# Two-layer transformer trunk with gated linear attention, softmax attention and gated FFN

A Trainium2 kernel in Tile, and a series of changes to it. Each change is traced through the code, then its result is given.

The kernel keeps 256 tokens as two halves of 128 partitions in `h` and runs two layers over them. Weights stream from HBM through `rawp`, and each unit is split on ScalarE and VectorE into a high and a low F32R part in `wp`, so that `mm3` and `times` build their products from three TensorE matmuls each, accumulated in the eight `acc` banks. Activations are normalised, transposed through PSUM and kept split in `Split` objects such as `uT`. Generators wrapped in `Task` interleave side work: each `tick()` counts down their yields, so the place of a write in the traced program depends on how many ticks have passed. Dependencies and slots are derived from that traced order, and `on` additionally chains the opening instructions of each engine.

## The inputs

The reference program's inputs, by name, type and shape:

~~~text
x: float32 [1, 256, 1024]
p: float32 [2, 1, 256, 256]
g_mix_pre: float32 [2, 1024]
w_in: float32 [2, 1024, 6688]
w_alpha_up: float32 [2, 2, 16, 512]
b_alpha: float32 [2, 2, 512]
g_gla_out: float32 [2, 256]
g_q_norm: float32 [2, 128]
g_k_norm: float32 [2, 128]
w_o_gla: float32 [2, 1024, 1024]
w_o_attn: float32 [2, 1024, 1024]
w_out: float32 [2, 1024, 1024]
g_mix_post: float32 [2, 1024]
g_ffn_pre: float32 [2, 1024]
w_ffn_in: float32 [2, 1024, 5632]
w_ffn_out: float32 [2, 2816, 1024]
g_ffn_post: float32 [2, 1024]
w_ple_proj: float32 [2, 256, 1024]
w_ple_gate: float32 [2, 1024, 1024]
g_ple_post: float32 [2, 1024]
~~~

## The kernel

This version passes the check below. Parts that the changes do not touch are left out, as marked.

~~~python
import math
from contextlib import ExitStack, nullcontext
from itertools import chain
import concourse.bass as bass
import concourse.tile as tile
from concourse import mybir
from concourse._compat import with_exitstack
from concourse.masks import make_identity
F32 = mybir.dt.float32
F32R = mybir.dt.float32r
BF16 = mybir.dt.bfloat16
AF = mybir.ActivationFunctionType
ALU = mybir.AluOpType
AX = mybir.AxisListType
P = 128
T = 256
D = 1024
DEPTH = 2
EPS = 1e-6
SCRATCH = 1024
AHEAD, EMPTY, EMPTY_FIRST = 400, 100, 1600
WAIT, WAIT_FIRST, WAIT_NEXT, WAIT_H, WAIT_FFN, WAIT_MIX = 6, 4, 9, 5, 4, 3
W = dict(r=5, z=6, s0=4, s=3, s1=9, o0=1, o=1, k=4, q=3, a0=1, a1=4, a2=4, a3=1, g=6)
STEPS_FIRST = "00 10 01 11 02 12 03 13".split()
STEPS = "00 01 02 10 03 11 12 13".split()
HIDDEN = 2816
NBLK = HIDDEN // 256
FFN = "uu12u34u5u67" "uo12o34o5o67" "poo12o345o67"
PLAIN, PAIRS = (4, 5, 10), (2, 6, 8)
OUT = (0, 1, 2, 3, 4, 5, 10, 6, 7, 8, 9)
WAIT_PAIR, WAIT_LAST = 9, (3, 4)
UNIT = 2112
RQ = ((0, 288), (288, 672), (672, 1056))
C_GQ, C_GK, C_GV, C_GG, C_RA = 0, 512, 1024, 2048, 3072
C_AQ, C_AK, C_GA, C_GB = 3104, 4128, 4640, 5664
@with_exitstack
def trunk_kernel(ctx: ExitStack, tc: tile.TileContext, a: dict, out: bass.AP):
    nc = tc.nc
    PSUM = bass.MemoryType.PSUM
    cp = ctx.enter_context(tc.tile_pool(name="cp", bufs=1))
    rawp = ctx.enter_context(tc.tile_pool(name="rawp", bufs=2))
    wp = ctx.enter_context(tc.tile_pool(name="wp", bufs=4))
    bigp = ctx.enter_context(tc.tile_pool(name="bigp", bufs=9))
    b4p = ctx.enter_context(tc.tile_pool(name="b4p", bufs=10))
    smp = ctx.enter_context(tc.tile_pool(name="smp", bufs=4))
    accp = ctx.enter_context(tc.tile_pool(name="accp", bufs=8, space=PSUM))
    uid = [0]
    part = ["start"]
    def nm(s):
        uid[0] += 1
        return f"{s}_{part[0]}_{uid[0]}"
    def big(dt=F32):
        return bigp.tile([P, 2048], dt, tag="big", name=nm("big"))
    def mid(dt=F32):
        return b4p.tile([P, 1024], dt, tag="mid", name=nm("mid"))
    def acc():
        return accp.tile([P, 512], F32, tag="acc", name=nm("acc"))
    def aux():
        return accp.tile([P, 512], F32, tag="acc", name=nm("aux"))
    def t512():
        return smp.tile([P, 512], F32, tag="t512", name=nm("t512"), bufs=5)
    def small(n, tag, bufs=None):
        return smp.tile([P, n], F32, tag=tag, name=nm(tag), **({"bufs": bufs} if bufs else {}))
    def mm(o, lhsT, rhs, start, stop):
        return nc.tensor.matmul(o, lhsT, rhs, start=start, stop=stop)
    def mm3(o, l, r, start, stop):
        (lh, ll), (rh, rl) = l, r
        mm(o, lh, rh, start, False)
        mm(o, lh, rl, False, False)
        mm(o, ll, rh, False, stop)
    def vmul(out, in0, in1):
        nc.vector.tensor_tensor(out=out, in0=in0, in1=in1, op=ALU.mult)
    def vsub(out, in0, in1):
        nc.vector.tensor_tensor(out=out, in0=in0, in1=in1, op=ALU.subtract)
    def split(hi, lo, src):
        nc.scalar.copy(hi, src)
        vsub(lo, src, hi.bitcast(F32))
    h = cp.tile([P, 2, D], F32, tag="h", name="h")
    line = {}
    def on(e, f, *args, **kw):
        with tc.issue_after(line[e].ins) if e in line else nullcontext():
            line[e] = f(*args, **kw)
    grow = mid()[0:1, :]
    on("dma", nc.sync.dma_start, grow, a["g_mix_pre"][0].unsqueeze(0))
    def load_x(hf):
        for j in range(2):
            c = slice(j * 512, (j + 1) * 512)
            on("dma", nc.sync.dma_start, h[:, hf, c], a["x"][0, hf * P : (hf + 1) * P, c])
    ident = cp.tile([P, P], F32, tag="ident", name="ident")
    make_identity(nc, ident)
    neghalf = cp.tile([P, 8], F32, tag="neghalf", name="neghalf")
    nc.gpsimd.memset(neghalf, -0.5)
    def unit(w, kh, c0):
        return lambda t: [
            (
                t[:, :2048].rearrange("p (k c) -> p k c", c=512),
                w[kh * 512 : (kh + 1) * 512, c0 : c0 + 512].rearrange("(k p) c -> p k c", p=P),
            )
        ]
    def unit_gate_up(w, kh, b):
        return lambda t: [
            (
                t[:, :2048].rearrange("p (k c) -> p k c", c=512)[:, :, s * 256 : (s + 1) * 256],
                w[kh * 512 : (kh + 1) * 512, s * HIDDEN + b * 256 : s * HIDDEN + (b + 1) * 256].rearrange(
                    "(k p) c -> p k c", p=P
                ),
            )
            for s in range(2)
        ]
    def unit_rows(w, n, c0=0, c1=D, parts=1):
        if parts == 2:
            return lambda t: [
                (t[:, k * (c1 - c0) : (k + 1) * (c1 - c0)], w[(2 * n + k) * P : (2 * n + k + 1) * P, c0:c1])
                for k in range(2)
            ]
        return lambda t: [
            (
                t[:, : 2 * (c1 - c0)].rearrange("p (k c) -> p k c", k=2),
                w[n * 256 : (n + 1) * 256, c0:c1].rearrange("(k p) c -> p k c", p=P),
            )
        ]
    plan = []
    for l in range(DEPTH):
        w = a["w_in"][l]
        plan += [unit_rows(w, n, C_RA, C_RA + 1056, 2 if l + n == 0 else 1) for n in range(4)]
        for c0 in (C_AK, C_GQ, C_GK, C_GV, C_GV + 512, C_GG, C_GG + 512, C_GA, C_GA + 512, C_GB, C_GB + 512):
            plan += [unit(w, kh, c0) for kh in range(2)]
        for j in range(2):
            for wo in (a["w_o_gla"][l], a["w_o_attn"][l]):
                plan += [unit(wo, kh, j * 512) for kh in range(2)]
        plan += [unit(a["w_out"][l], kh, j * 512) for kh in range(2) for j in range(2)]
        w = a["w_ffn_in"][l]
        blocks = [[unit_gate_up(w, kh, b) for kh in range(2)] for b in range(NBLK)]
        plan += blocks[0] + blocks[1]
        plains = [u for b in PLAIN for u in blocks[b]]
        pairs = [[unit(w, kh, c + b * 256) for kh in range(2) for c in (0, HIDDEN)] for b in PAIRS]
        outs = [unit_rows(a["w_ffn_out"][l], n) for n in OUT]
        for x in FFN.replace("p", ""):
            if x == "1":
                pair = pairs.pop(0)
            plan.append(plains.pop(0) if x == "u" else outs.pop(0) if x == "o" else (pair, int(x)))
        plan += outs
        plan += [unit_rows(a["w_ple_proj"][l], 0)]
        plan += [unit(a["w_ple_gate"][l], kh, j * 512) for kh in range(2) for j in range(2)]
    class Load:
        def __init__(self, make, own=None, waits=False):
            self.make, self.own, self.waits, self.raw, self.n = make, own, waits, None, 0
        def start(self):
            if self.own:
                self.raw = self.own()
            else:
                self.raw = rawp.tile([P, UNIT], F32, tag="raw", name=nm("raw"))
            return self.make(self.raw)
    class Stream:
# ... lines 155 to 174 left out
        def lent(self, tag):
            if tag == "wh":
                self.held += 1
                self.lend = False
            return wp.tile([P, UNIT], F32R, tag=tag, name=nm("lent")).bitcast(F32)
        def load(self, between=lambda: None):
            self.room += 1
            self.start(between)
        def start(self, between=lambda: None):
            while self.loads and (self.lend or not self.loads[0].waits) and (self.loads[0].own or self.room):
                x = self.loads.pop(0)
                self.room -= not x.own
                moves = x.start()
                for dst, src in moves:
                    if self.open:
                        nc.sync.dma_start(dst, src)
                    else:
                        on("dma", nc.sync.dma_start, dst, src)
                    between()
                x.n = sum(math.prod(dst.shape[1:]) for dst, _ in moves)
        def put(self, x, parts=2):
            wh = wp.tile([P, UNIT], F32R, tag="wh", name=nm("wh"))
            wl = wp.tile([P, UNIT], F32R, tag="wl", name=nm("wl"))
            self.ready.append((wh, wl))
            self.held += 1
            cuts = [slice(j * x.n // parts, (j + 1) * x.n // parts) for j in range(parts)]
            return [(wh[:, c], wl[:, c], x.raw[:, c]) for c in cuts]
        def pieces(self):
            return self.jobs.pop(0)()
        def plain(self, x):
            return self.put(x)
        def made(self, x):
            for piece in self.put(x):
                split(*piece)
# ... lines 209 to 231 left out
        def fill(self):
            while self.open and self.held < self.depth and self.jobs:
                pieces = self.jobs.pop(0)()
                for piece in pieces or ():
                    split(*piece)
                if pieces:
                    self.load()
        def take(self):
            self.fill()
            return self.ready.pop(0)
        def done(self, n=1):
            self.held -= n
            self.start()
            self.fill()
    ws = Stream(4)
    def gain(v, t, n):
        nc.sync.dma_start(t[:, :n], v.unsqueeze(0).broadcast_to([P, n]))
        return t[:, :n]
    class Task:
        def __init__(self, gen, name, group=None):
            self.gen, self.name, self.left, self.over, self.group = gen, name, 0, False, group
            tasks.append(self)
            self.go()
        def go(self):
            kept, part[0] = part[0], self.name
            self.left = next(self.gen, None)
            part[0] = kept
            if self.left is None:
                self.over = True
                tasks.remove(self)
        def need(self):
            while not self.over:
                self.go()
    tasks = []
    def tick():
        for t in list(tasks):
            t.left -= 1
            if t.left <= 0:
                t.go()
    class Split:
        def __init__(self):
            self.t = {}
            self.makers = {0: [], 1: []}
        def at(self, k, n, t0, tn):
            if k // 4 not in self.t:
                self.t[k // 4] = big(F32R).rearrange("p (k s t) -> p k s t", s=2, t=T)
            t = self.t[k // 4]
            return [t[:, k % 4 : k % 4 + n, s, t0 : t0 + tn] for s in range(2)]
        def need(self, hf, k=None):
            kept = []
            for t in self.makers[hf]:
                if k is None or t.group in (None, k // 4):
                    t.need()
                else:
                    kept.append(t)
            self.makers[hf] = kept
        def put(self, src, k, n, t0, tn):
            split(*self.at(k, n, t0, tn), src.rearrange("p (k t) -> p k t", t=tn))
        def tok(self, k, hf):
            return [t[:, 0, :] for t in self.at(k, 1, hf * P, P)]
        def all(self, k):
            return [t[:, 0, :] for t in self.at(k, 1, 0, T)]
    def transpose_in(sp, src, k, n, hf, plain=None):
        ps = aux()
        for i in range(n):
            nc.tensor.transpose(ps[:, i * P : (i + 1) * P], src[:, i * P : (i + 1) * P], ident)
        with tc.high_priority(AHEAD):
            sp.put(ps[:, : n * P], k, n, hf * P, P)
        if plain is not None:
            nc.scalar.copy(plain, ps[:, : n * P])
    last_pow = [None]
    def in_turn():
        return tc.issue_after(last_pow[0].ins) if last_pow[0] is not None else nullcontext()
    def inv_sqrt(t, n, mul, add):
        with in_turn():
            nc.gpsimd.tensor_scalar(out=t, in0=t, scalar1=mul, scalar2=add, op0=ALU.mult, op1=ALU.add)
        last_pow[0] = nc.gpsimd.tensor_tensor(out=t, in0=t, in1=neghalf[:, :n], op=ALU.pow)
    last_square = [None]
    def row_rstd(parts, behind=None):
        ss, junk = small(3, "ss"), t512()
        for j, src in enumerate(parts):
# ... lines 313 to 333 left out
    def scale_gain(out, in0, r, g):
        nc.vector.scalar_tensor_tensor(out=out, in0=in0, scalar=r, in1=g, op0=ALU.mult, op1=ALU.mult)
    def halves(t):
        return [t[:, j * 512 : (j + 1) * 512] for j in range(2)]
    def turn_in(sp, x, hf, wait, plain=None):
        def turn():
            yield wait
            for j, y in enumerate(halves(x)):
                transpose_in(sp, y, 4 * j, 4, hf, plain and plain[j])
        sp.makers[hf].append(Task(turn(), part[0]))
    def pre_norm(g, hf, sp, wait=WAIT, plain=None):
        x, gs = halves(h[:, hf, :]), halves(g)
        with tc.high_priority(AHEAD):
            xn = mid()
            r = row_rstd(x)
            for j, y in enumerate(halves(xn)):
                scale_gain(y, x[j], r, gs[j])
        turn_in(sp, xn, hf, wait, plain)
    def post_norm_add(parts, g, hf, behind=None, store=None):
        with tc.high_priority(AHEAD):
            yt = mid()
# ... lines 355 to 359 left out
            for j, (src, c) in enumerate(zip(parts, cuts)):
                with tc.issue_after(last_square[0].ins) if j and len(parts) == 3 and behind is not None else nullcontext():
                    vmul(yt[:, c], src, g[:, c])
            for c in cuts if store else (slice(0, 512), slice(512, 1024)):
                x = h[:, hf, c]
                nc.vector.scalar_tensor_tensor(out=x, in0=yt[:, c], scalar=r, in1=x, op0=ALU.mult, op1=ALU.add)
                if store:
                    store(c)
    def amode(o, sp, hf, k0, w, first, last, c0=0):
        wh, wl = (t[:, :2048].rearrange("p (k c) -> p k c", c=512)[:, :, c0 : c0 + o.shape[-1]] for t in w)
        sp.need(hf, k0)
        for k in range(4):
            mm3(o, sp.tok(k0 + k, hf), (wh[:, k, :], wl[:, k, :]), first and k == 0, last and k == 3)
            if k % 2 and (k == 3 or o.shape[-1] == 512):
                tick()
    def wmode(os_, sp, k0, w, first, last):
        wh, wl = (t[:, :2048].rearrange("p (k c) -> p k c", c=512) for t in w)
        for hf in range(2):
            sp.need(hf, k0)
        for f in range(4):
            o = os_[f // 2][:, (f % 2) * T : (f % 2 + 1) * T]
            s = slice(f * P, (f + 1) * P)
            for k in range(4):
                mm3(
                    o, (wh[:, k, s], wl[:, k, s]), sp.all(k0 + k),
                    first and k == 0 and f % 2 == 0, last and k == 3 and f % 2 == 1,
                )
            tick()
    def times(o, act, first=True):
        wh, wl = (t[:, :2048].rearrange("p (k c) -> p k c", c=512) for t in ws.take())
        for k in range(4):
            (ah, al), h, lo = act(k), wh[:, k, :], wl[:, k, :]
            for n, (x, y) in enumerate(((ah, h), (ah, lo), (al, h))):
                nc.tensor.matmul(
                    o, x, y, start=first and k + n == 0, stop=k == 3 and n == 2, skip_group_check=not first
                )
            if k % 2:
                tick()
        ws.done()
    def sums(x):
        made = []
        def make():
            yield 1
            (a11, a12), (a21, a22) = x
            s2 = t512()
            vsub(a22, a21, a22)
            vsub(s2, a11, a22)
            vsub(a12, a12, s2)
            yield 1
            vsub(a21, a21, a11)
            for s in (a12, a22, a21, s2):
                parts = halves(mid(F32R))
                split(*parts, s)
                made.append([p.rearrange("p (k t) -> p k t", t=P) for p in parts])
                yield 1
        return made, Task(make(), part[0])
    def seven(sp, forms, gated):
        made, task = forms
        quad = lambda hf, j: lambda k: sp.tok(4 * j + k, hf)
        form = lambda i: lambda k: [p[:, k, :] for p in made[i]]
        def add(out, x, y):
            nc.vector.tensor_tensor(out=out, in0=x, in1=y, op=ALU.add)
        (p1, v), (p3, p7) = (halves(mid()) for _ in range(2))
        c11 = acc()
        times(c11, quad(0, 0))
        nc.scalar.copy(p1, c11)
        yield
        task.need()
        o = acc()
        times(o, form(0))
        nc.scalar.copy(p3, o)
        yield
        p5 = acc()
        times(p5, form(1))
        yield
        o = acc()
        times(o, form(2))
        nc.scalar.copy(p7, o)
        yield
        o = acc()
        times(o, form(3))
        vsub(v, o, p1)
        add(v, p5, v)
        c12, c22 = p3, p7
        add(c12, v, p3)
        add(c22, v, p7)
        yield
        times(c11, quad(0, 1), False)
        gated(0, c11, c12)
        yield
        times(p5, quad(1, 1), False)
        vsub(v, p5, c22)
        gated(1, v, c22)
        yield
    def project_t(sp):
        o = [acc(), acc()]
        for kh in range(2):
            wmode(o, sp, kh * 4, ws.take(), kh == 0, kh == 1)
            ws.done()
        return o
    def project(sp):
        o = [acc(), acc()]
        for kh in range(2):
            w = ws.take()
            for hf in range(2):
                amode(o[hf], sp, hf, kh * 4, w, kh == 0, kh == 1)
            ws.done()
        return o
    def by_half(sp, then):
        us = {}
        for hf in range(2):
            o = [acc(), acc()]
            if hf == 1:
                o = [o[0], o[1][:, 0:256], acc()[:, 0:256]]
            for kh in range(2):
                for j in range(2):
                    if hf == 0:
                        us[kh, j] = ws.take()
                for j, t in enumerate(o):
                    amode(t, sp, hf, kh * 4, us[kh, min(j, 1)], kh == 0, kh == 1, 256 * (j == 2))
# ... lines 480 to 482 left out
    def rope_tables(l):
        ropes = []
        tab = mid()
        cosT, sinT = (tab[:, i * 256 : (i + 1) * 256].rearrange("p (s d) -> p s d", d=P) for i in range(2))
        nc.sync.dma_start(cosT, a["rope_cos"].rearrange("(s p) d -> p s d", p=P))
        nc.sync.dma_start(sinT, a["rope_sin"].rearrange("(s p) d -> p s d", p=P))
        for i, gname in enumerate(("g_q_norm", "g_k_norm")):
            gn = gain(a[gname][l], tab[:, 512 + i * P : 512 + (i + 1) * P], P)
            rt = small(512, f"rope{i}", 1)
            ct, sn = (t.rearrange("p (s d) -> p s d", d=P) for t in (rt[:, 0:256], rt[:, 256:512]))
            nc.gpsimd.tensor_tensor(out=ct, in0=cosT, in1=gn.unsqueeze(1).broadcast_to([P, 2, P]), op=ALU.mult)
            quad = lambda t: t.rearrange("p (x y i) -> p x y i", x=2, y=2)
            for y in range(2):
                for hf in range(2):
                    nc.gpsimd.tensor_tensor(
                        out=quad(sn[:, hf, :])[:, :, y, :],
                        in0=quad(sinT[:, hf, :])[:, :, y, :],
                        in1=quad(gn)[:, :, 1 - y, :],
                        op=ALU.mult,
                    )
            ropes.append((ct, sn))
        return ropes
    def up_weights(l):
        up = mid()[0:81, :].rearrange("p (d c) -> p d c", d=2)
        wup = mid(F32R)[0:81, :].rearrange("p (d c) -> p d c", d=2)
        nc.gpsimd.memset(up, 0.0)
        for r in (0, 32, 64):
            nc.sync.dma_start(up[r : r + 16], a["w_alpha_up"][l].rearrange("d r c -> r d c"))
            nc.sync.dma_start(up[r + 16 : r + 17], a["b_alpha"][l].unsqueeze(0))
        nc.scalar.copy(wup, up)
        vsub(wup[64:81], up[64:81], wup[64:81].bitcast(F32))
        return wup
    ones = mid()[0:1, 0:P]
    nc.gpsimd.memset(ones, 1.0)
    load_x(0)
    x1 = [lambda: load_x(1)]
    ws.load(lambda: x1 and x1.pop()())
    ws.load()
    unit_a, unit_b = ws.pieces()
    warm, gps = accp.tile([P, 512], F32, tag="acc", name="warm"), [aux(), aux()]
    def warm_up(n):
        for _ in range(n):
            on("pe", nc.tensor.transpose, warm[:, 0:P], ident, ident)
    warm_up(6)
    for dst, src in zip(gps, halves(grow)):
        on("pe", mm, dst, ones, src, True, True)
    warm_up(3)
    uT = Split()
    ss, rs, xn = [small(2, "ss") for _ in range(2)], [small(1, "rstd") for _ in range(2)], [mid(), mid()]
    hv = lambda hf, j: h[:, hf, j * 512 : (j + 1) * 512]
    def square(hf, j):
        on("act", nc.scalar.activation, t512(), hv(hf, j), AF.Square, scale=1.0 / 32.0, accum_out=ss[hf][:, j : j + 1])
    def rstd(hf):
        on("pool", nc.gpsimd.tensor_scalar,
           out=rs[hf], in0=ss[hf][:, 0:1], scalar1=ss[hf][:, 1:2], scalar2=EPS, op0=ALU.add, op1=ALU.add)
        on("pool", nc.gpsimd.tensor_tensor, out=rs[hf], in0=rs[hf], in1=neghalf[:, 0:1], op=ALU.pow)
        last_pow[0] = line["pool"]
    def normed(hf, k, n):
        c, cg = slice(k * P, (k + n) * P), slice(k % 4 * P, (k % 4 + n) * P)
        on("dve", nc.vector.scalar_tensor_tensor, out=xn[hf][:, c], in0=h[:, hf, c], scalar=rs[hf],
           in1=gps[k // 4][:, cg], op0=ALU.mult, op1=ALU.mult)
    def split_here(hi, lo, src):
        on("act", nc.scalar.copy, hi, src)
        on("dve", nc.vector.tensor_tensor, out=lo, in0=src, in1=hi.bitcast(F32), op=ALU.subtract)
    def turned(hf, k, n):
        ps = aux()
        for i in range(n):
            on("pe", nc.tensor.transpose, ps[:, i * P : (i + 1) * P], xn[hf][:, (k + i) * P : (k + i + 1) * P], ident)
        split_here(*uT.at(k, n, hf * P, P), ps[:, : n * P].rearrange("p (k t) -> p k t", t=P))
    def start():
        square(0, 0)
        square(0, 1)
        rstd(0)
        normed(0, 0, 2)
        split_here(*unit_a)
        square(1, 0)
        turned(0, 0, 2)
        normed(0, 2, 2)
        warm_up(4)
        square(1, 1)
        rstd(1)
        split_here(*unit_b)
        ws.load()
        normed(1, 0, 4)
        unit_c, unit_d = ws.pieces()
        yield 3
        turned(1, 0, 2)
        split_here(*unit_c)
        turned(0, 2, 2)
        split_here(*unit_d)
        turned(1, 2, 2)
        ws.load()
        for hf in range(2):
            normed(hf, 4, 4)
        yield 2
        for piece in ws.pieces():
            split_here(*piece)
        ws.load()
        ws.open = True
        ws.fill()
        yield WAIT_FIRST
        for hf in range(2):
            turned(hf, 4, 4)
    Task(start(), part[0])
    keep = cp.tile([P, 512], BF16, tag="keep", name="keep")
    nc.gpsimd.memset(keep, 1.0)
    nc.gpsimd.memset(keep.rearrange("p (c t) -> p c t", t=P)[:, :, 0:1], 0.0)
    raT = cp.tile([81, 2, T], F32R, tag="raT", name="raT")
    last_act, wup_next = None, None
    for l in range(DEPTH):
        part[0] = f"{l}rq"
        after_start = tc.issue_after(line["dma"].ins) if l == 0 else nullcontext()
        if l == 0:
            with after_start:
                ropes = rope_tables(0)
            wup = up_weights(0)
        if last_act is not None:
            with tc.issue_after(last_act.ins):
                lntab = nc.scalar.preload_act_table_set("natural_log_exp_and_others")
        else:
            lntab = nc.scalar.preload_act_table_set("natural_log_exp_and_others")
        def rope(src, n, tabs, hf, dst):
            ct, sn = tabs
            t2 = t512()
            hv = lambda t: t[:, : n * P].rearrange("p (h d) -> p h d", d=P)
            vmul(hv(dst), hv(src), ct[:, hf, :].unsqueeze(1).broadcast_to([P, n, P]))
            quad = lambda t: t.rearrange("p h (x y i) -> p h x y i", x=2, y=2)
            vmul(
                quad(hv(t2)),
                quad(hv(src))[:, :, :, ::-1, :],
                quad(sn[:, hf, :].unsqueeze(1)).broadcast_to([P, n, 2, 2, 32]),
            )
            nc.vector.tensor_tensor(out=hv(dst), in0=hv(dst), in1=hv(t2), op=ALU.add)
        def head_ss(src, n, junk, ss):
            for i in range(n):
                s = slice(i * P, (i + 1) * P)
                nc.scalar.activation(junk[:, s], src[:, s], AF.Square, accum_out=ss[:, i : i + 1])
# ... lines 620 to 641 left out
        def put_q(hf, b, o):
            qr, ss = qrs[hf], qss[hf]
            with tc.high_priority(EMPTY if l else EMPTY_FIRST):
                if b == 0:
                    ranks.append(Task(put_ranks(o, hf), part[0]))
                c0, c1 = RQ[b]
                lo = 32 if b == 0 else 0
                n, hd = (c1 - c0 - lo) // P, max(c0 - 32, 0) // P
                src, dst = o[:, lo : c1 - c0], qr[:, hd * P : (hd + n) * P]
                head_ss(src, n, dst, ss[:, hd : hd + n])
                inv_sqrt(ss[:, hd : hd + n], n, 1.0, P * EPS)
                rope(src, n, ropes[0], hf, dst)
        def rq_step(o, hf, b, u):
            c0, c1 = RQ[b]
            uT.need(hf)
            for k in range(2):
                s = slice(k * 1056 + c0, k * 1056 + c1)
                mm3(
                    o[:, : c1 - c0], uT.tok(2 * u + k, hf), [t[:, s] for t in us[u]],
                    u == 0 and k == 0, u == 3 and k == 1,
                )
            tick()
# ... lines 664 to 736 left out
        def turn_p(pr_):
            res = []
            for s in range(2):
                ps = aux()
                for i in range(4):
                    nc.tensor.transpose(ps[:, i * P : (i + 1) * P], pr_[:, i, s * P : (s + 1) * P], ident)
                pT = halves(mid(F32R))
                split(pT[0], pT[1], ps)
                res.append(pT)
            return res
# ... lines 747 to 772 left out
        def attention():
            for g_ in range(2):
                part[0] = f"{l}at{g_}"
                yield from attend(g_)
# ... lines 777 to 855 left out
        def outputs(hf, pr):
            o = aux()
            ss = small(8, "hss")
            for i in range(2):
                hd = 2 * pr + i
                c = slice(hd * 256, (hd + 1) * 256)
                oh = o[:, i * 256 : (i + 1) * 256]
                for s in range(2):
                    idx = hf if s == hf else (2 if s == 0 else 3)
                    mm3(oh, [t[:, hd, idx, :] for t in sc], [t[:, s, c] for t in v], s == 0, s == 1)
                nc.scalar.activation(
                    on[:, hf, c], oh, AF.Square, scale=1.0 / 16.0, accum_out=ss[:, i : i + 1]
                )
            inv_sqrt(ss[:, 0:2], 2, 1.0, EPS)
            for i in range(2):
                hd = 2 * pr + i
                scale_gain(
                    on[:, hf, hd * 256 : (hd + 1) * 256], o[:, i * 256 : (i + 1) * 256], ss[:, i : i + 1], ggla
                )
        v = []
        def gla():
            decays(0)
            yield W["z"]
            decays(1)
            yield W["s0"]
            sc.extend(big(F32R).rearrange("p (h s t) -> p h s t", h=4, t=P) for _ in range(2))
            for hd in range(4):
                scores(hd)
                yield W["s1"] if hd == 1 else W["s"]
            while not valued[0]:
                yield 1
            yield W["o0"]
            for hf in range(2):
                for pr in range(2):
                    outputs(hf, pr)
                    yield W["o"]
            ws.depth = 4
        valued = [False]
        gla = Task(gla(), f"{l}gla")
        part[0] = f"{l}v"
        v.extend(
            wp.tile([P, UNIT], F32R, tag=tag, name=nm("v"))[:, :2048].rearrange("p (s c) -> p s c", s=2)
            for tag in ("wh", "wl")
        )
        for j in range(2):
            for hf, o in enumerate(project(uT)):
                split(*(t[:, hf, j * 512 : (j + 1) * 512] for t in v), o)
        valued[0] = True
        part[0] = f"{l}gg"
        gg = big().rearrange("p (s c) -> p s c", s=2)
        for j in range(2):
            o = project(uT)
            for hf in range(2):
                nc.scalar.copy(gg[:, hf, j * 512 : (j + 1) * 512], o[hf])
        gT = Split()
        def out_gate():
            while not (gla.over and attention.over):
                yield 1
            for hf in range(2):
                sg = mid()
                with tc.issue_after(last_exp[0].ins):
                    nc.scalar.activation(sg, gg[:, hf, :], AF.Sigmoid)
                for j, t in enumerate(halves(sg)):
                    s = slice(j * 512, (j + 1) * 512)
                    vmul(t, t, gg[:, hf, s])
                    vmul(t, t, on[:, hf, s])
                turn_in(gT, sg, hf, W["g"])
        ogate = Task(out_gate(), f"{l}gg")
        part[0] = f"{l}gate"
        sgate = []
        for br in range(2):
            t = big().rearrange("p (s c) -> p s c", s=2)
            for j in range(2):
                for hf, o in enumerate(project(uT)):
                    with tc.issue_after(last_exp[0].ins):
                        nc.scalar.activation(t[:, hf, j * 512 : (j + 1) * 512], o, AF.Sigmoid)
            sgate.append(t)
        part[0] = f"{l}merge"
        mixT = Split()
        ogate.need()
        for j in range(2):
            for br, src in enumerate((gT, aT)):
                for hf, o in enumerate(project(src)):
                    sl = [s[:, hf, j * 512 : (j + 1) * 512] for s in sgate]
                    vmul(sl[br], o, sl[br])
                    if br == 1:
                        nc.vector.tensor_tensor(out=sl[0], in0=sl[0], in1=sl[1], op=ALU.add)
                        def turn(src=sl[0], j=j, hf=hf):
                            yield WAIT_MIX
                            transpose_in(mixT, src, 4 * j, 4, hf)
                        mixT.makers[hf].append(Task(turn(), part[0], j))
        if l + 1 < DEPTH:
            ropes = rope_tables(l + 1)
        part[0] = f"{l}wout"
        gpost = gain(a["g_mix_post"][l], mid(), D)
        gpre = gain(a["g_ffn_pre"][l], mid(), D)
        u2 = Split()
        plain = [halves(mid()) for _ in range(2)]
        def after_out(hf, o):
            post_norm_add(o, gpost, hf)
            pre_norm(gpre, hf, u2, plain=plain[hf])
        by_half(mixT, after_out)
        part[0] = f"{l}ffnin"
        hid = Split()
        us = [[ws.take() for _ in range(2)] for _ in range(2)]
        def turned(src, k, n, hf, wait=WAIT_FFN):
            def turn():
                yield wait
                transpose_in(hid, src, k, n, hf)
            hid.makers[hf].append(Task(turn(), part[0], k // 4))
        for hf in range(2):
            ws.lend = hf == 1
            for b in range(2):
                o = acc()
                for kh in range(2):
                    amode(o, u2, hf, kh * 4, us[b][kh], kh == 0, kh == 1)
                    if hf == 1:
                        ws.done()
                sg = t512()
                nc.scalar.activation(sg[:, 0:256], o[:, 0:256], AF.Silu)
                vmul(sg[:, 0:256], o[:, 256:512], sg[:, 0:256])
                turned(sg[:, 0:256], 2 * b, 2, hf)
                if (hf, b) == (1, 0):
                    forms = sums(plain)
        def block(b):
            sg = t512()
            o = [acc(), acc()]
            for kh in range(2):
                w = ws.take()
                for hf in range(2):
                    amode(o[hf], u2, hf, kh * 4, w, kh == 0, kh == 1)
                ws.done()
                if kh == 1:
                    for hf in range(2):
                        c = slice(hf * 256, (hf + 1) * 256)
                        nc.scalar.activation(sg[:, c], o[hf][:, 0:256], AF.Silu)
                        vmul(sg[:, c], o[hf][:, 256:512], sg[:, c])
                    def turn():
                        yield WAIT_FFN
                        ps = aux()
                        for k in range(2):
                            for hf in range(2):
                                nc.tensor.transpose(
                                    ps[:, k * T + hf * P : k * T + (hf + 1) * P],
                                    sg[:, hf * 256 + k * P : hf * 256 + (k + 1) * P], ident,
                                )
                        with tc.high_priority(AHEAD):
                            hid.put(ps, 2 * b, 2, 0, T)
                    t = Task(turn(), part[0], 2 * b // 4)
                    for hf in range(2):
                        hid.makers[hf].append(t)
                yield
        def pair(b):
            def gated(hf, gate, up):
                sg = t512()
                nc.scalar.activation(sg, gate, AF.Silu)
                vmul(sg, up, sg)
                turned(sg, 2 * b, 4, hf, WAIT_LAST[hf] if b == PAIRS[-1] else WAIT_PAIR)
            return seven(u2, forms, gated)
        o = []
        def out_step(n, hf, w):
            if not o:
                o.extend([acc(), acc()] for _ in range(2))
            wh, wl = (t[:, :2048].rearrange("p (k c) -> p k c", c=512) for t in w)
            for kk in range(2):
                k = 2 * n + kk
                hid.need(hf, k)
                for j in range(2):
                    mm3(
                        o[hf][j], hid.tok(k, hf), (wh[:, 2 * kk + j, :], wl[:, 2 * kk + j, :]),
                        n == OUT[0] and kk == 0, n == OUT[-1] and kk == 1,
                    )
                tick()
        def turn_p_in():
            yield 16
            ps = aux()
            for k in range(2):
                for hf in range(2):
                    nc.tensor.transpose(
                        ps[:, k * T + hf * P : k * T + (hf + 1) * P], pin[:, hf, k * P : (k + 1) * P], ident
                    )
            split(pT[0], pT[1], ps.rearrange("p (k t) -> p k t", t=T))
# ... lines 1038 to 1110 left out
_INS = [
# ... lines 1112 to 1115 left out
def _rope_tables():
    import numpy as np
    t = np.arange(T)
    inv = (np.float32(10000.0) ** (-np.arange(0, 64, 2, dtype=np.float32) / np.float32(64))).astype(np.float32)
    pos = np.stack([t // 64, t % 64], axis=1).astype(np.float32)
    ang = (pos[:, :, None] * inv[None, None, :]).astype(np.float32)
    c, s = np.cos(ang), np.sin(ang)
    cos = np.stack([c, c], axis=2).reshape(T, P).astype(np.float32)
    sin = np.stack([-s, s], axis=2).reshape(T, P).astype(np.float32)
    return cos, sin
def kernel(**inputs):
# ... lines 1127 to 1135 left out
    for name, arr in named:
        arr = _np.ascontiguousarray(arr)
        arrays[f"in_{name}_dram"] = arr
        aps[name] = nc.dram_tensor(
            f"in_{name}_dram", arr.shape, _mybir.dt.from_np(arr.dtype), kind="ExternalInput"
        ).ap()
    out = nc.dram_tensor("out_0_dram", (1, T, D), _mybir.dt.float32, kind="ExternalOutput").ap()
# ... lines 1143 to 1147 left out
~~~

## The check

Each version is built for the chip and then run in the instruction-level simulator with its race detector on. The run must end, and the outputs must be finite and agree with the reference within bounds. A version can fail by a data race (a PSUM bank conflict among them), a semaphore race, a deadlock, NaN or inf, wrong values, a read of memory that it has not written, or a refusal by the build. The simulator fills memory that was never written with NaN and refuses most reads of bytes that still belong to an earlier tile. Tile gives a tile its slot at its first write; tiles of one tag take their slots in the order in which the code first writes them, while other ready work may be reordered; a deadlock over slots is found when the kernel is built.

## Change 1, to the kernel above

~~~diff
--- before.py
+++ after.py
@@ -80,8 +80,12 @@
     def on(e, f, *args, **kw):
         with tc.issue_after(line[e].ins) if e in line else nullcontext():
             line[e] = f(*args, **kw)
-    grow = mid()[0:1, :]
-    on("dma", nc.sync.dma_start, grow, a["g_mix_pre"][0].unsqueeze(0))
+    keep = cp.tile([P, 512], BF16, tag="keep", name="keep")
+    on("dve", nc.vector.memset, keep, 1.0)
+    on("dve", nc.vector.memset, keep.rearrange("p (c t) -> p c t", t=P)[:, :, 0:1], 0.0)
+    gmix = mid()
+    def load_gain(c0, c1):
+        on("dma", nc.sync.dma_start, gmix[:, c0:c1], a["g_mix_pre"][0, c0:c1].unsqueeze(0).broadcast_to([P, c1 - c0]))
     def load_x(hf):
         for j in range(2):
             c = slice(j * 512, (j + 1) * 512)
@@ -512,21 +516,18 @@
         nc.scalar.copy(wup, up)
         vsub(wup[64:81], up[64:81], wup[64:81].bitcast(F32))
         return wup
-    ones = mid()[0:1, 0:P]
-    nc.gpsimd.memset(ones, 1.0)
     load_x(0)
-    x1 = [lambda: load_x(1)]
-    ws.load(lambda: x1 and x1.pop()())
+    load_gain(0, 256)
+    load_x(1)
     ws.load()
-    unit_a, unit_b = ws.pieces()
-    warm, gps = accp.tile([P, 512], F32, tag="acc", name="warm"), [aux(), aux()]
+    load_gain(256, 1024)
+    ws.load()
+    (ah, al, a_raw), (bh, bl, b_raw) = ws.pieces()
+    warm = accp.tile([P, 512], F32, tag="acc", name="warm")
     def warm_up(n):
         for _ in range(n):
-            on("pe", nc.tensor.transpose, warm[:, 0:P], ident, ident)
-    warm_up(6)
-    for dst, src in zip(gps, halves(grow)):
-        on("pe", mm, dst, ones, src, True, True)
-    warm_up(3)
+            on("pe", mm, warm, keep[:, 0:P], keep, True, True)
+    warm_up(13)
     uT = Split()
     ss, rs, xn = [small(2, "ss") for _ in range(2)], [small(1, "rstd") for _ in range(2)], [mid(), mid()]
     hv = lambda hf, j: h[:, hf, j * 512 : (j + 1) * 512]
@@ -538,36 +539,41 @@
         on("pool", nc.gpsimd.tensor_tensor, out=rs[hf], in0=rs[hf], in1=neghalf[:, 0:1], op=ALU.pow)
         last_pow[0] = line["pool"]
     def normed(hf, k, n):
-        c, cg = slice(k * P, (k + n) * P), slice(k % 4 * P, (k % 4 + n) * P)
+        c = slice(k * P, (k + n) * P)
         on("dve", nc.vector.scalar_tensor_tensor, out=xn[hf][:, c], in0=h[:, hf, c], scalar=rs[hf],
-           in1=gps[k // 4][:, cg], op0=ALU.mult, op1=ALU.mult)
+           in1=gmix[:, c], op0=ALU.mult, op1=ALU.mult)
     def split_here(hi, lo, src):
         on("act", nc.scalar.copy, hi, src)
         on("dve", nc.vector.tensor_tensor, out=lo, in0=src, in1=hi.bitcast(F32), op=ALU.subtract)
-    def turned(hf, k, n):
+    def turn(hf, k, n):
         ps = aux()
         for i in range(n):
             on("pe", nc.tensor.transpose, ps[:, i * P : (i + 1) * P], xn[hf][:, (k + i) * P : (k + i + 1) * P], ident)
-        split_here(*uT.at(k, n, hf * P, P), ps[:, : n * P].rearrange("p (k t) -> p k t", t=P))
+        return *uT.at(k, n, hf * P, P), ps[:, : n * P].rearrange("p (k t) -> p k t", t=P)
+    def turned(hf, k, n):
+        split_here(*turn(hf, k, n))
     def start():
-        square(0, 0)
-        square(0, 1)
+        first, rest = slice(0, 288), slice(288, 1056)
+        for hf in range(2):
+            for j in range(2):
+                square(hf, j)
         rstd(0)
         normed(0, 0, 2)
-        split_here(*unit_a)
-        square(1, 0)
         turned(0, 0, 2)
-        normed(0, 2, 2)
         warm_up(4)
-        square(1, 1)
+        split_here(ah[:, first], al[:, first], a_raw[:, first])
         rstd(1)
-        split_here(*unit_b)
+        normed(1, 0, 2)
+        split_here(ah[:, rest], al[:, rest], a_raw[:, rest])
+        split_here(bh[:, first], bl[:, first], b_raw[:, first])
+        split_here(bh[:, rest], bl[:, rest], b_raw[:, rest])
         ws.load()
-        normed(1, 0, 4)
         unit_c, unit_d = ws.pieces()
         yield 3
         turned(1, 0, 2)
+        normed(0, 2, 2)
         split_here(*unit_c)
+        normed(1, 2, 2)
         turned(0, 2, 2)
         split_here(*unit_d)
         turned(1, 2, 2)
@@ -584,9 +590,6 @@
         for hf in range(2):
             turned(hf, 4, 4)
     Task(start(), part[0])
-    keep = cp.tile([P, 512], BF16, tag="keep", name="keep")
-    nc.gpsimd.memset(keep, 1.0)
-    nc.gpsimd.memset(keep.rearrange("p (c t) -> p c t", t=P)[:, :, 0:1], 0.0)
     raT = cp.tile([81, 2, T], F32R, tag="raT", name="raT")
     last_act, wup_next = None, None
     for l in range(DEPTH):
~~~

The change broadcasts `g_mix_pre` into `gmix` by DMA instead of through matmuls of `ones` and `grow`, warms up with `keep`, and reorders the opening loads, norms and splits. Two things are to be checked: whether every column of `xn`, `uT` and the first weight unit is written before its first reader, and whether `gmix`, held until the last `normed`, leaves enough `mid` slots for the tiles that follow.

`start` splits columns 0:288 and 288:1056 of `ah`, `al`, then of `bh`, `bl`, so all 2112 columns are written before `yield 3`. `normed(hf, 0, 2)`, `normed(hf, 2, 2)` and `normed(hf, 4, 4)` cover columns 0:256, 256:512 and 512:1024 of each `xn`, and each stands ahead of the `turned` call with the same arguments. Both `load_gain` calls, 1024 columns together, precede them.

Each `rq_step` ends in one `tick()`, and `RQ` has three ranges. Entry "00" of `STEPS_FIRST` finds `turned(0, 0, 2)` already traced. After three ticks come `turned(1, 0, 2)`, unit 1 and blocks 2 and 3, ahead of "10" and "01". Blocks 4 to 7 follow at tick 3 + 2 + 4 = 9, ahead of "02", the thirteenth call.

`mid` has ten slots, and `gmix` and the two `xn` are the first three tiles written. The last reader of `gmix`, `normed(1, 4, 4)`, waits on its chain for weight splits and transposes of `xn`. Those write no further `mid` tile, so the slot of `gmix` returns whatever waits behind it, and seven slots serve meanwhile.

Verdict: it passes the check.

Result: the version passed the check.

## Change 2, to the kernel above

This one passes the check and is taken as given; some later changes start from it.

~~~diff
--- before.py
+++ after.py
@@ -29,6 +29,7 @@
 PLAIN, PAIRS = (4, 5, 10), (2, 6, 8)
 OUT = (0, 1, 2, 3, 4, 5, 10, 6, 7, 8, 9)
 WAIT_PAIR, WAIT_LAST = 9, (3, 4)
+GATES = "uuu1u2m34m5m67m"
 UNIT = 2112
 RQ = ((0, 288), (288, 672), (672, 1056))
 C_GQ, C_GK, C_GV, C_GG, C_RA = 0, 512, 1024, 2048, 3072
@@ -123,11 +124,14 @@
     for l in range(DEPTH):
         w = a["w_in"][l]
         plan += [unit_rows(w, n, C_RA, C_RA + 1056, 2 if l + n == 0 else 1) for n in range(4)]
-        for c0 in (C_AK, C_GQ, C_GK, C_GV, C_GV + 512, C_GG, C_GG + 512, C_GA, C_GA + 512, C_GB, C_GB + 512):
+        for c0 in (C_AK, C_GQ, C_GK, C_GV, C_GV + 512, C_GG, C_GG + 512):
             plan += [unit(w, kh, c0) for kh in range(2)]
-        for j in range(2):
-            for wo in (a["w_o_gla"][l], a["w_o_attn"][l]):
-                plan += [unit(wo, kh, j * 512) for kh in range(2)]
+        by_block = lambda w, c: [unit(w, kh, c + j * 512) for j in range(2) for kh in range(2)]
+        gates, merges = by_block(w, C_GA), by_block(a["w_o_gla"][l], 0)
+        pair = [unit(w, kh, C_GB + j * 512) for kh in range(2) for j in range(2)]
+        for x in GATES:
+            plan.append(gates.pop(0) if x == "u" else merges.pop(0) if x == "m" else (pair, int(x)))
+        plan += by_block(a["w_o_attn"][l], 0)
         plan += [unit(a["w_out"][l], kh, j * 512) for kh in range(2) for j in range(2)]
         w = a["w_ffn_in"][l]
         blocks = [[unit_gate_up(w, kh, b) for kh in range(2)] for b in range(NBLK)]
@@ -400,7 +404,7 @@
         made = []
         def make():
             yield 1
-            (a11, a12), (a21, a22) = x
+            (a11, a12), (a21, a22) = x() if callable(x) else x
             s2 = t512()
             vsub(a22, a21, a22)
             vsub(s2, a11, a22)
@@ -890,6 +894,7 @@
                     outputs(hf, pr)
                     yield W["o"]
             ws.depth = 4
+            ws.lend = True
         valued = [False]
         gla = Task(gla(), f"{l}gla")
         part[0] = f"{l}v"
@@ -922,28 +927,62 @@
                 turn_in(gT, sg, hf, W["g"])
         ogate = Task(out_gate(), f"{l}gg")
         part[0] = f"{l}gate"
-        sgate = []
-        for br in range(2):
-            t = big().rearrange("p (s c) -> p s c", s=2)
+        sgate = [None, None]
+        mixT = Split()
+        def sigmoid(br, hf, j, src):
+            if sgate[br] is None:
+                sgate[br] = big().rearrange("p (s c) -> p s c", s=2)
+            with tc.issue_after(last_exp[0].ins):
+                nc.scalar.activation(sgate[br][:, hf, j * 512 : (j + 1) * 512], src, AF.Sigmoid)
+        def blocks(sp, then):
             for j in range(2):
-                for hf, o in enumerate(project(uT)):
-                    with tc.issue_after(last_exp[0].ins):
-                        nc.scalar.activation(t[:, hf, j * 512 : (j + 1) * 512], o, AF.Sigmoid)
-            sgate.append(t)
+                o = [acc(), acc()]
+                for kh in range(2):
+                    w = ws.take()
+                    for hf in range(2):
+                        amode(o[hf], sp, hf, kh * 4, w, kh == 0, kh == 1)
+                    ws.done()
+                    if kh == 1:
+                        for hf in range(2):
+                            then(j, hf, o[hf])
+                    yield
+        def whole():
+            res = [halves(mid()) for _ in range(2)]
+            for hf in range(2):
+                for j in range(2):
+                    hi, lo = (t.bitcast(F32) for t in uT.at(4 * j, 4, hf * P, P))
+                    nc.vector.tensor_tensor(
+                        out=res[hf][j].rearrange("p (k t) -> p k t", t=P), in0=hi, in1=lo, op=ALU.add
+                    )
+            return res
+        def gate_b(hf, c0, c1):
+            for j, src in enumerate((c0, c1)):
+                sigmoid(1, hf, j, src)
+        def merge(br):
+            def then(j, hf, o):
+                sl = [s[:, hf, j * 512 : (j + 1) * 512] for s in sgate[: br + 1]]
+                vmul(sl[br], o, sl[br])
+                if br == 1:
+                    nc.vector.tensor_tensor(out=sl[0], in0=sl[0], in1=sl[1], op=ALU.add)
+                    def turn():
+                        yield WAIT_MIX
+                        transpose_in(mixT, sl[0], 4 * j, 4, hf)
+                    mixT.makers[hf].append(Task(turn(), part[0], j))
+            return then
+        forms = sums(whole)
+        steps = {
+            "u": blocks(uT, lambda j, hf, o: sigmoid(0, hf, j, o)),
+            "m": blocks(gT, merge(0)),
+            "s": seven(uT, forms, gate_b),
+        }
+        for x in GATES:
+            if x == "m":
+                ogate.need()
+            next(steps["s" if x.isdigit() else x])
+        ws.lend = False
         part[0] = f"{l}merge"
-        mixT = Split()
-        ogate.need()
-        for j in range(2):
-            for br, src in enumerate((gT, aT)):
-                for hf, o in enumerate(project(src)):
-                    sl = [s[:, hf, j * 512 : (j + 1) * 512] for s in sgate]
-                    vmul(sl[br], o, sl[br])
-                    if br == 1:
-                        nc.vector.tensor_tensor(out=sl[0], in0=sl[0], in1=sl[1], op=ALU.add)
-                        def turn(src=sl[0], j=j, hf=hf):
-                            yield WAIT_MIX
-                            transpose_in(mixT, src, 4 * j, 4, hf)
-                        mixT.makers[hf].append(Task(turn(), part[0], j))
+        for _ in blocks(aT, merge(1)):
+            pass
         if l + 1 < DEPTH:
             ropes = rope_tables(l + 1)
         part[0] = f"{l}wout"
~~~

## Change 3, on top of change 1

~~~diff
--- before.py
+++ after.py
@@ -571,9 +571,7 @@
         unit_c, unit_d = ws.pieces()
         yield 3
         turned(1, 0, 2)
-        normed(0, 2, 2)
         split_here(*unit_c)
-        normed(1, 2, 2)
         turned(0, 2, 2)
         split_here(*unit_d)
         turned(1, 2, 2)
@@ -590,6 +588,9 @@
         for hf in range(2):
             turned(hf, 4, 4)
     Task(start(), part[0])
+    keep = cp.tile([P, 512], BF16, tag="keep", name="keep")
+    nc.gpsimd.memset(keep, 1.0)
+    nc.gpsimd.memset(keep.rearrange("p (c t) -> p c t", t=P)[:, :, 0:1], 0.0)
     raT = cp.tile([81, 2, T], F32R, tag="raT", name="raT")
     last_act, wup_next = None, None
     for l in range(DEPTH):
~~~

The change removes `normed(0, 2, 2)` and `normed(1, 2, 2)` from `start` and allocates and fills a second `keep` tile after the task is created. Two things are to be checked: whether the second `keep` can take the single slot of its tag only after the `warm_up` matmuls have read the first, and whether columns 256 to 511 of both `xn` tiles are written before `turned` transposes them.

The first `keep` is read by `warm_up(13)` and by `warm_up(4)` inside `start`, seventeen matmuls, all traced before `yield 3` and so before `Task(start(), part[0])` returns. `cp` has `bufs=1`, so the `nc.gpsimd.memset` of the second `keep` waits until those matmuls have read, and none of them needs the second tile. It is filled with the same ones and zeros. That place holds.

`normed(hf, k, n)` writes columns `k * P` to `(k + n) * P` of `xn[hf]`. The calls that remain are `normed(0, 0, 2)`, `normed(1, 0, 2)` and the loop of `normed(hf, 4, 4)`, which cover 0:256 and 512:1024. Columns 256:512 of both tiles have no writer.

After `yield 3`, `turned(0, 2, 2)` transposes `xn[0][:, 256:384]` and `xn[0][:, 384:512]` into `ps`. `xn[0]` is among the first three tiles of a tag with ten slots, so these bytes were never written and hold NaN. Every element written to `ps` is NaN, and `split_here` would carry it into blocks 2 and 3 of `uT`. `turned(1, 2, 2)` meets the same gap later.

Verdict: it produces NaN or inf.

Result: the version produced NaN or inf.

~~~text
NonfiniteError: aux_start_34_222 has 32768 nan elements, 100%
~~~

## Change 4, on top of change 2

~~~diff
--- before.py
+++ after.py
@@ -32,6 +32,7 @@
 GATES = "uuu1u2m34m5m67m"
 UNIT = 2112
 RQ = ((0, 288), (288, 672), (672, 1056))
+FIRST = (0, 0, 288), (0, 288, 1056), (1, 0, 1056)
 C_GQ, C_GK, C_GV, C_GG, C_RA = 0, 512, 1024, 2048, 3072
 C_AQ, C_AK, C_GA, C_GB = 3104, 4128, 4640, 5664
 @with_exitstack
@@ -81,12 +82,17 @@
     def on(e, f, *args, **kw):
         with tc.issue_after(line[e].ins) if e in line else nullcontext():
             line[e] = f(*args, **kw)
-    grow = mid()[0:1, :]
-    on("dma", nc.sync.dma_start, grow, a["g_mix_pre"][0].unsqueeze(0))
+    keep = cp.tile([P, 512], BF16, tag="keep", name="keep")
+    on("dve", nc.vector.memset, keep, 1.0)
+    on("dve", nc.vector.memset, keep.rearrange("p (c t) -> p c t", t=P)[:, :, 0:1], 0.0)
+    grow = mid()
+    on("pool", nc.gpsimd.memset, grow, 0.0)
     def load_x(hf):
         for j in range(2):
             c = slice(j * 512, (j + 1) * 512)
             on("dma", nc.sync.dma_start, h[:, hf, c], a["x"][0, hf * P : (hf + 1) * P, c])
+    load_x(0)
+    on("dma", nc.sync.dma_start, grow[0:1, :], a["g_mix_pre"][0].unsqueeze(0))
     ident = cp.tile([P, P], F32, tag="ident", name="ident")
     make_identity(nc, ident)
     neghalf = cp.tile([P, 8], F32, tag="neghalf", name="neghalf")
@@ -108,11 +114,11 @@
             )
             for s in range(2)
         ]
-    def unit_rows(w, n, c0=0, c1=D, parts=1):
-        if parts == 2:
+    def unit_rows(w, n, c0=0, c1=D, parts=None):
+        if parts:
             return lambda t: [
-                (t[:, k * (c1 - c0) : (k + 1) * (c1 - c0)], w[(2 * n + k) * P : (2 * n + k + 1) * P, c0:c1])
-                for k in range(2)
+                (t[:, k * (c1 - c0) + x : k * (c1 - c0) + y], w[(2 * n + k) * P : (2 * n + k + 1) * P, c0 + x : c0 + y])
+                for k, x, y in parts
             ]
         return lambda t: [
             (
@@ -123,7 +129,7 @@
     plan = []
     for l in range(DEPTH):
         w = a["w_in"][l]
-        plan += [unit_rows(w, n, C_RA, C_RA + 1056, 2 if l + n == 0 else 1) for n in range(4)]
+        plan += [unit_rows(w, n, C_RA, C_RA + 1056, FIRST if l + n == 0 else None) for n in range(4)]
         for c0 in (C_AK, C_GQ, C_GK, C_GV, C_GV + 512, C_GG, C_GG + 512):
             plan += [unit(w, kh, c0) for kh in range(2)]
         by_block = lambda w, c: [unit(w, kh, c + j * 512) for j in range(2) for kh in range(2)]
@@ -516,9 +522,8 @@
         nc.scalar.copy(wup, up)
         vsub(wup[64:81], up[64:81], wup[64:81].bitcast(F32))
         return wup
-    ones = mid()[0:1, 0:P]
-    nc.gpsimd.memset(ones, 1.0)
-    load_x(0)
+    ones = mid()[:, 0:P]
+    on("dve", nc.vector.memset, ones, 1.0)
     x1 = [lambda: load_x(1)]
     ws.load(lambda: x1 and x1.pop()())
     ws.load()
@@ -526,14 +531,18 @@
     warm, gps = accp.tile([P, 512], F32, tag="acc", name="warm"), [aux(), aux()]
     def warm_up(n):
         for _ in range(n):
-            on("pe", nc.tensor.transpose, warm[:, 0:P], ident, ident)
+            on("pe", mm, warm, keep[:, 0:P], keep, True, True)
+    def spread(j):
+        on("pe", mm, gps[j], ones, halves(grow)[j], True, True)
     warm_up(6)
-    for dst, src in zip(gps, halves(grow)):
-        on("pe", mm, dst, ones, src, True, True)
+    spread(0)
     warm_up(3)
     uT = Split()
     ss, rs, xn = [small(2, "ss") for _ in range(2)], [small(1, "rstd") for _ in range(2)], [mid(), mid()]
     hv = lambda hf, j: h[:, hf, j * 512 : (j + 1) * 512]
+    def square_here(hf, j):
+        on("dve", nc.vector.scalar_tensor_tensor, out=t512(), in0=hv(hf, j), scalar=1.0 / 1024.0, in1=hv(hf, j),
+           op0=ALU.mult, op1=ALU.mult, accum_out=ss[hf][:, j : j + 1])
     def square(hf, j):
         on("act", nc.scalar.activation, t512(), hv(hf, j), AF.Square, scale=1.0 / 32.0, accum_out=ss[hf][:, j : j + 1])
     def rstd(hf):
@@ -554,23 +563,28 @@
             on("pe", nc.tensor.transpose, ps[:, i * P : (i + 1) * P], xn[hf][:, (k + i) * P : (k + i + 1) * P], ident)
         split_here(*uT.at(k, n, hf * P, P), ps[:, : n * P].rearrange("p (k t) -> p k t", t=P))
     def start():
+        cut = lambda piece, c: [t[:, c] for t in piece]
+        first, rest = cut(unit_a, slice(0, 288)), cut(unit_a, slice(288, 1056))
         square(0, 0)
         square(0, 1)
         rstd(0)
         normed(0, 0, 2)
-        split_here(*unit_a)
+        split_here(*first)
         square(1, 0)
+        square_here(1, 1)
         turned(0, 0, 2)
-        normed(0, 2, 2)
-        warm_up(4)
-        square(1, 1)
+        spread(1)
         rstd(1)
+        split_here(*rest)
+        normed(1, 0, 2)
         split_here(*unit_b)
         ws.load()
-        normed(1, 0, 4)
         unit_c, unit_d = ws.pieces()
         yield 3
         turned(1, 0, 2)
+        normed(0, 2, 2)
+        normed(1, 2, 2)
+        yield 2
         split_here(*unit_c)
         turned(0, 2, 2)
         split_here(*unit_d)
@@ -588,9 +602,6 @@
         for hf in range(2):
             turned(hf, 4, 4)
     Task(start(), part[0])
-    keep = cp.tile([P, 512], BF16, tag="keep", name="keep")
-    nc.gpsimd.memset(keep, 1.0)
-    nc.gpsimd.memset(keep.rearrange("p (c t) -> p c t", t=P)[:, :, 0:1], 0.0)
     raT = cp.tile([81, 2, T], F32R, tag="raT", name="raT")
     last_act, wup_next = None, None
     for l in range(DEPTH):
~~~

The change reorders the opening loads, cuts the first unit by `FIRST`, spreads `grow` with full-partition matmuls, moves one square to `nc.vector`, and delays the `unit_c` split by `yield 2`. Two things are to be checked: whether `grow` is zero outside row 0 and holds the gain when `spread` reads it, and whether the third and fourth `uT` blocks and `unit_c` are written before `rq_step` reads them.

`grow` is set to 0.0 over all 128 partitions on the pool queue, and the load into `grow[0:1, :]` is traced after that memset on the same tile, so it waits for it. `ones` is 1.0 over 128 partitions. The Trainium skill, page "TensorE: Matmul & The Clock Gate", gives a matmul as `lhsT.T @ rhs`, so every output row of `spread(j)` is row 0 plus 127 zeros: the gain. Both `spread` calls follow the load. `spread(0)` precedes `normed(0, 0, 2)`, and `spread(1)` precedes `normed(hf, 4, 4)`, which alone uses `gps[1]`.

`FIRST` loads 288 + 768 + 1056 = 2112 columns, all split before `yield 3`. Each `rq_step` ticks once and `RQ` has three ranges, so "00" and "10" of `STEPS_FIRST` are six calls on unit 0 and blocks 0 and 1. `turned(1, 0, 2)` and both `normed(hf, 2, 2)` follow tick 3. `unit_c`, `unit_d` and `turned(hf, 2, 2)` follow tick 5, and "01" reads them in the seventh call. Blocks 4 to 7 follow tick 3 + 2 + 2 + 4 = 11, ahead of "02", the thirteenth.

Verdict: it passes the check.

Result: the version passed the check.

## Change 5, on top of change 2

~~~diff
--- before.py
+++ after.py
@@ -19,7 +19,8 @@
 EPS = 1e-6
 SCRATCH = 1024
 AHEAD, EMPTY, EMPTY_FIRST = 400, 100, 1600
-WAIT, WAIT_FIRST, WAIT_NEXT, WAIT_H, WAIT_FFN, WAIT_MIX = 6, 4, 9, 5, 4, 3
+WAIT, WAIT_FIRST, WAIT_NEXT, WAIT_H, WAIT_FFN, WAIT_BLOCK = 6, 4, 9, 5, 4, 6
+WAIT_MIX = 4, 6
 W = dict(r=5, z=6, s0=4, s=3, s1=9, o0=1, o=1, k=4, q=3, a0=1, a1=4, a2=4, a3=1, g=6)
 STEPS_FIRST = "00 10 01 11 02 12 03 13".split()
 STEPS = "00 01 02 10 03 11 12 13".split()
@@ -389,7 +390,7 @@
                     first and k == 0 and f % 2 == 0, last and k == 3 and f % 2 == 1,
                 )
             tick()
-    def times(o, act, first=True):
+    def times(o, act, first=True, then=None):
         wh, wl = (t[:, :2048].rearrange("p (k c) -> p k c", c=512) for t in ws.take())
         for k in range(4):
             (ah, al), h, lo = act(k), wh[:, k, :], wl[:, k, :]
@@ -399,6 +400,8 @@
                 )
             if k % 2:
                 tick()
+        if then:
+            then()
         ws.done()
     def sums(x):
         made = []
@@ -424,36 +427,32 @@
         def add(out, x, y):
             nc.vector.tensor_tensor(out=out, in0=x, in1=y, op=ALU.add)
         (p1, v), (p3, p7) = (halves(mid()) for _ in range(2))
-        c11 = acc()
-        times(c11, quad(0, 0))
-        nc.scalar.copy(p1, c11)
+        c11, p5, o = acc(), acc(), []
+        c12, c22 = p3, p7
+        def product(i, then):
+            o[:] = [acc()]
+            times(o[0], form(i), True, then)
+        def both():
+            add(v, o[0], v)
+            add(c12, v, p3)
+            add(c22, v, p7)
+        def last():
+            vsub(v, p5, c22)
+            gated(1, v, c22)
+        times(c11, quad(0, 0), True, lambda: nc.scalar.copy(p1, c11))
         yield
         task.need()
-        o = acc()
-        times(o, form(0))
-        nc.scalar.copy(p3, o)
+        product(0, lambda: nc.scalar.copy(p3, o[0]))
         yield
-        p5 = acc()
-        times(p5, form(1))
+        times(p5, form(1), True, lambda: vsub(v, p5, p1))
         yield
-        o = acc()
-        times(o, form(2))
-        nc.scalar.copy(p7, o)
+        product(2, lambda: nc.scalar.copy(p7, o[0]))
         yield
-        o = acc()
-        times(o, form(3))
-        vsub(v, o, p1)
-        add(v, p5, v)
-        c12, c22 = p3, p7
-        add(c12, v, p3)
-        add(c22, v, p7)
+        product(3, both)
         yield
-        times(c11, quad(0, 1), False)
-        gated(0, c11, c12)
+        times(c11, quad(0, 1), False, lambda: gated(0, c11, c12))
         yield
-        times(p5, quad(1, 1), False)
-        vsub(v, p5, c22)
-        gated(1, v, c22)
+        times(p5, quad(1, 1), False, last)
         yield
     def project_t(sp):
         o = [acc(), acc()]
@@ -941,10 +940,10 @@
                     w = ws.take()
                     for hf in range(2):
                         amode(o[hf], sp, hf, kh * 4, w, kh == 0, kh == 1)
-                    ws.done()
                     if kh == 1:
                         for hf in range(2):
                             then(j, hf, o[hf])
+                    ws.done()
                     yield
         def whole():
             res = [halves(mid()) for _ in range(2)]
@@ -965,7 +964,7 @@
                 if br == 1:
                     nc.vector.tensor_tensor(out=sl[0], in0=sl[0], in1=sl[1], op=ALU.add)
                     def turn():
-                        yield WAIT_MIX
+                        yield WAIT_MIX[hf]
                         transpose_in(mixT, sl[0], 4 * j, 4, hf)
                     mixT.makers[hf].append(Task(turn(), part[0], j))
             return then
@@ -1008,12 +1007,12 @@
                 o = acc()
                 for kh in range(2):
                     amode(o, u2, hf, kh * 4, us[b][kh], kh == 0, kh == 1)
-                    if hf == 1:
-                        ws.done()
                 sg = t512()
                 nc.scalar.activation(sg[:, 0:256], o[:, 0:256], AF.Silu)
                 vmul(sg[:, 0:256], o[:, 256:512], sg[:, 0:256])
                 turned(sg[:, 0:256], 2 * b, 2, hf)
+                if hf == 1:
+                    ws.done(2)
                 if (hf, b) == (1, 0):
                     forms = sums(plain)
         def block(b):
@@ -1023,14 +1022,13 @@
                 w = ws.take()
                 for hf in range(2):
                     amode(o[hf], u2, hf, kh * 4, w, kh == 0, kh == 1)
-                ws.done()
                 if kh == 1:
                     for hf in range(2):
                         c = slice(hf * 256, (hf + 1) * 256)
                         nc.scalar.activation(sg[:, c], o[hf][:, 0:256], AF.Silu)
                         vmul(sg[:, c], o[hf][:, 256:512], sg[:, c])
                     def turn():
-                        yield WAIT_FFN
+                        yield WAIT_BLOCK
                         ps = aux()
                         for k in range(2):
                             for hf in range(2):
@@ -1043,6 +1041,7 @@
                     t = Task(turn(), part[0], 2 * b // 4)
                     for hf in range(2):
                         hid.makers[hf].append(t)
+                ws.done()
                 yield
         def pair(b):
             def gated(hf, gate, up):
~~~

The change issues the evacuation of the results in `seven`, `blocks`, the FFN opening and `block` before `ws.done`, regroups the sums in `seven`, and alters the waits before several transposes. Two things are to be checked: whether `v`, `c12` and `c22` hold the same sums as before when `gated` reads them, and whether the later `ws.done` calls and the longer-held `t512` tiles still let every load and slot request complete.

In `seven` the third product runs `vsub(v, p5, p1)`, giving p5 - p1. The fifth runs `both`: `v` becomes o + p5 - p1, `c12` becomes v + p3, `c22` becomes v + p7. The removed lines formed o - p1 + p5 and the same two sums. `p3` and `p7` are copied by products 0 and 2 beforehand, and `product` runs `o[:] = [acc()]` before its `times`, so each `then` reads its own bank. `times(p5, quad(1, 1), False, last)` adds to the partial sum kept in `p5`, and `last` forms p5 - c22 before `gated`.

Each `ws.done` still answers its takes, and no take stands between the old place and the new one. The FFN opening takes four units, the two `ws.done(2)` calls return four, and the next take follows both.

`t512` has five slots. A `block` tile now waits six ticks, while the next block's tile is written eight or more ticks later, after two `u` steps of four. One block tile, two tiles of a `pair` and `s2` make four, so every slot request is met.

Verdict: it passes the check.

Result: the version passed the check.

## Change 6, on top of change 1

~~~diff
--- before.py
+++ after.py
@@ -572,8 +572,9 @@
         yield 3
         turned(1, 0, 2)
         normed(0, 2, 2)
+        normed(1, 2, 2)
+        yield 2
         split_here(*unit_c)
-        normed(1, 2, 2)
         turned(0, 2, 2)
         split_here(*unit_d)
         turned(1, 2, 2)
@@ -590,6 +591,9 @@
         for hf in range(2):
             turned(hf, 4, 4)
     Task(start(), part[0])
+    keep = cp.tile([P, 512], BF16, tag="keep", name="keep")
+    nc.gpsimd.memset(keep, 1.0)
+    nc.gpsimd.memset(keep.rearrange("p (c t) -> p c t", t=P)[:, :, 0:1], 0.0)
     raT = cp.tile([81, 2, T], F32R, tag="raT", name="raT")
     last_act, wup_next = None, None
     for l in range(DEPTH):
~~~

The change moves `normed(1, 2, 2)` ahead of a new `yield 2` that precedes the split of `unit_c`, and allocates and fills a second `keep` tile after the task is created. Two things are to be checked: whether `unit_c` and the third and fourth `uT` blocks are written before `rq_step` reads them, and whether the second `keep` gets its slot only after `warm_up` has finished with the first.

After `yield 3` come `turned(1, 0, 2)` and both `normed(hf, 2, 2)`. After `yield 2`, at tick 5, come `split_here(*unit_c)`, `turned(0, 2, 2)`, `split_here(*unit_d)` and `turned(1, 2, 2)`. Each `rq_step` ends in one `tick()` and `RQ` has three ranges, so "00" and "10" of `STEPS_FIRST` are calls one to six and read unit 0 with blocks 0 and 1. The fourth call, of half 1, finds `turned(1, 0, 2)` traced. Unit 1 and blocks 2 and 3 are first read by "01", the seventh call, two calls after they are written. Unit 2 follows tick 7 and blocks 4 to 7 tick 11, both ahead of "02", the thirteenth call.

`warm_up(13)` and `warm_up(4)` read the first `keep` in seventeen matmuls, all traced before `yield 3`. The second `keep` is written after `Task(start(), part[0])` returns. With `bufs=1` in `cp`, its first memset waits for those matmuls, which need nothing from it. Its two memsets then store the same ones and zeros over the whole tile.

Verdict: it passes the check.

Result: the version passed the check.

## Change 7, on top of change 6

~~~diff
--- before.py
+++ after.py
@@ -572,9 +572,8 @@
         yield 3
         turned(1, 0, 2)
         normed(0, 2, 2)
+        split_here(*unit_c)
         normed(1, 2, 2)
-        yield 2
-        split_here(*unit_c)
         turned(0, 2, 2)
         split_here(*unit_d)
         turned(1, 2, 2)
~~~

The change removes the `yield 2` in `start` and places the split of `unit_c` between `normed(0, 2, 2)` and `normed(1, 2, 2)`. Two things are to be checked: whether the `on` chains for `act` and `dve` in the new order avoid a cyclic wait with the loads, and whether columns 256 to 511 of `xn[1]` are written before `turned(1, 2, 2)` reads them.

In this resume the `act` chain holds the copies of `turned(1, 0, 2)`, `unit_c`, `turned(0, 2, 2)`, `unit_d` and `turned(1, 2, 2)`. The `dve` chain holds the five matching subtractions in the same order, with `normed(0, 2, 2)` after the first, `normed(1, 2, 2)` after the second and both `normed(hf, 4, 4)` last. A subtraction waits for its own copy. A copy waits for a transpose whose `normed` stands earlier on `dve`, or for the raw tile of unit 1. That tile is the second of two `rawp` slots and was loaded before `start` was created. The third load waits for the splits of unit 0, ahead of `yield 3`, and the next `ws.load()` stands behind `split_here(*unit_d)`. Every wait points backwards in the code, so no circle forms.

`normed(1, 2, 2)` writes `xn[1][:, 256:512]` from `h`, `rs[1]` and `gmix[:, 256:512]`, which `load_x(1)`, `rstd(1)` and `load_gain(256, 1024)` filled. `turned(1, 2, 2)` transposes columns 256:384 and 384:512 three calls later and waits for that write. All of this follows tick 3, and "01", the first entry to read unit 1, starts with the seventh `rq_step`.

Verdict: it passes the check.

Result: the version passed the check.
